# A change to a kernel

A Trainium2 kernel in raw Bass. Each change is traced through the code before it is run; then its result is given, and at the end why.

## The inputs

From the reference program:

~~~python
D_MODEL = 1024
BATCH = 1
SEQ = 128
DEPTH = 2
DEC_BATCH = 1
DEC_SEQ = 1024
PAST_LEN = 128
GRID_W = 64
EPS = 1e-6
D_A = 512
SHORT_K = 3
EMB_DIM = 33
FILT_ORDER = 64
DECAY_TARGET = 1e-2
FAST_DECAY_PCT = 0.3
SLOW_DECAY_PCT = 1.5
MIN_DECAY = math.log(DECAY_TARGET) / SLOW_DECAY_PCT
MAX_DECAY = math.log(DECAY_TARGET) / FAST_DECAY_PCT
N_HEADS_B = 8
Q_RANK = 256
KV_RANK = 256
NOPE_DIM = 64
ROPE_DIM = 32
V_DIM = 64
ROPE_BASE = 10000.0
D_B = N_HEADS_B * V_DIM
QK_DIM = NOPE_DIM + ROPE_DIM
ATTN_SCALE = 1.0 / math.sqrt(QK_DIM)
Q_BLOCK = 128
D_C = 1024
N_GROUPS_C = 8
G_C = D_C // N_GROUPS_C
N_EVEN = (DEPTH + 1) // 2
N_ODD = DEPTH // 2
IN_E = 4 * D_A + Q_RANK + KV_RANK + ROPE_DIM + D_B
SPLIT_E = [3 * D_A, 4 * D_A, 4 * D_A + Q_RANK, 4 * D_A + Q_RANK + KV_RANK, 4 * D_A + Q_RANK + KV_RANK + ROPE_DIM]
kernel_name = 'hybrid_hyena_mla_fnet_prefix_step'
~~~

The reference program's inputs, by name, type and shape:

~~~text
x_prompt: float32 [1, 128, 1024]
x_sample: float32 [1, 1024, 1024]
c: float32 [1, 1024]
cache_ckv: float32 [1, 1, 128, 256]
cache_krope: float32 [1, 1, 128, 32]
c_ctx: float32 [1024]
norm_g: float32 [2, 1024]
w_mod: float32 [2, 1024, 3072]
b_mod: float32 [2, 3072]
w_in_e: float32 [1, 1024, 3104]
conv_w: float32 [1, 3, 1536]
conv_b: float32 [1, 1536]
filt_w1: float32 [1, 33, 64]
filt_b1: float32 [1, 64]
filt_w2: float32 [1, 64, 64]
filt_b2: float32 [1, 64]
filt_w3: float32 [1, 64, 1024]
hyena_skip: float32 [1, 512]
q_norm_g: float32 [1, 256]
kv_norm_g: float32 [1, 256]
w_uq: float32 [1, 256, 768]
w_ukv: float32 [1, 256, 1024]
w_out_e: float32 [1, 1024, 1024]
w_in_o: float32 [1, 1024, 2048]
fnet_w: float32 [1, 8, 128, 128]
w_out_o: float32 [1, 1024, 1024]
final_g: float32 [1024]
~~~

## The kernel

This version passes the check below. Parts that the changes do not touch are left out, as marked.

~~~python
import math
from contextlib import ExitStack
import numpy as np
import concourse.bass as bass
from concourse import mybir
F32 = mybir.dt.float32
ALU = mybir.AluOpType
ACT = mybir.ActivationFunctionType
P = 128
D = 1024
KT = D // P
LS, LP = 1024, 128
TOK = LS + LP
NT = TOK // P
PROMPT = NT - 1
CHUNKS = [(0, 512), (512, 512), (1024, 128)]
EPS = 1e-6
DA = 512
CA = DA // P
BANDS = 16
EMB = 2 * BANDS + 1
FO = 64
HEADS, NOPE, ROPE, VD, RANK = 8, 64, 32, 64, 256
QK = NOPE + ROPE
SCALE = 1.0 / math.sqrt(QK)
PAST = 128
KEYS = PAST + LS
ALLKEYS = KEYS + LP
KS3 = KEYS // 3
GRID_W = 64
HALF = LS // 2
NK = HALF // P
GROUPS = 8
FQ = HALF // 2 + 2
LAT = 2 * RANK + ROPE
R_BMOD, R_NG, R_CW, R_CB, R_SKIP, R_ALL = 0, 48, 64, 100, 112, 116
MAGIC = 1.5 * 2.0 ** 23
TWO_PI_HI = 6.28125
TWO_PI_LO = float(np.float32(2 * math.pi - 6.28125))
PI_IN = 3.1415925
def build(nc, T):
    ctx = ExitStack()
    with ctx:
        def sb(name, width):
            return ctx.enter_context(nc.sbuf_tensor(name, [P, width], F32))
        def sem(name):
            return ctx.enter_context(nc.semaphore(name))
        def sems(name, n):
            return [sem(f"{name}{i}") for i in range(n)]
        def split(ap, a):
            return ap.rearrange("p (a b) -> p a b", a=a)
        H = sb("H", 18432)
        H2 = 9216
        SCR = sb("SCR", 9600)
        WR = sb("WR", 5120)
        VR = sb("VR", 5120)
        KR_ = sb("KEYS", 7424)
        bank = ctx.enter_context(nc.psum_tensor("bank", [P, 8, 512], F32))
        def banks(b, n, lo, hi):
            return bank[:, b:b + n, :].rearrange("p a n -> p (a n)")[:, lo:hi]
        ident = sb("ident", P)
# ... lines 62 to 66 left out
        cond = split(sb("cond", 16)[:, :], KT)
# ... lines 68 to 72 left out
        rope_q = sb("rope_q", LS)
# ... lines 74 to 88 left out
        nmax = sb("nmax", 2)
        rsum = sb("rsum", 2)
        rinv = sb("rinv", 2)
        wm = [split(H[:, 4096 * i:4096 * (i + 1)], KT) for i in range(2)]
        hT = split(H[:, 0:KT * TOK], KT)
        w_lat = split(H[:, H2:H2 + KT * LAT], KT)
        sd = H[:, 0:NT * 2 * DA].rearrange("p (t s n) -> p t s n", t=NT, s=2)
        zz = H[:, H2:H2 + NK * 4 * DA].rearrange("p (k q n) -> p k q n", k=NK, q=4)
        yT = split(H[:, 0:KT * TOK], KT)
# ... lines 98 to 119 left out
        qT = [SCR[:, TOK * i:TOK * (i + 1)] for i in range(2)]
        px = [SCR[:, TOK * (2 + i):TOK * (3 + i)] for i in range(2)]
        pT = [split(SCR[:, TOK * (4 + i):TOK * (5 + i)], NT) for i in range(2)]
        opair = split(SCR[:, TOK * 6:TOK * 7], NT)
        sgate = SCR[:, TOK * 7:TOK * 8]
        wr = [split(WR[:, 1024 * i:1024 * (i + 1)], KT) for i in range(5)]
        decay = split(WR[:, 0:NT * DA], NT)
        tf = [WR[:, 2048 * i:2048 * (i + 1)].rearrange("p (q n k) -> p q n k", q=4, n=NK) for i in range(2)]
        vf_in = [WR[:, TOK * i:TOK * (i + 1)] for i in range(2)]
        xg_in = [WR[:, TOK * (2 + i):TOK * (3 + i)] for i in range(2)]
        w_v = split(WR[:, 0:1024], 2)
        w_q = [split(WR[:, 1024 + 256 * i:1280 + 256 * i], 2) for i in range(2)]
        w_k = [split(WR[:, 1536 + 128 * i:1664 + 128 * i], 2) for i in range(2)]
        rtmp = WR[:, 1792:2304]
        csw = WR[:, 2048:2304]
        fw = WR[:, 2304:2432]
        gateb = split(WR[:, 2560:4608], 2)
# ... lines 137 to 140 left out
        vall = split(VR[:, :], 10)
# ... lines 142 to 145 left out
        cqT = split(KR_[:, 0:2304], 2)
        keysT = split(KR_[:, 2304:4864], 2)
        kT = [KR_[:, 4864 + 1280 * i:6144 + 1280 * i] for i in range(2)]
# ... lines 149 to 154 left out
        consts_made = sem("consts_made")
        vec_in, small_in, wlat_in, ckc_in = sem("vec_in"), sem("small_in"), sem("wlat_in"), sem("ckc_in")
        vec_T, cols_made, cond_made = sem("vec_T"), sem("cols_made"), sem("cond_made")
        wm_in, wm_used, mod_made = sems("wm_in", 2), sems("wm_used", 2), sem("mod_made")
        x_in = sems("x_in", NT)
        x_sq, x_rs, x_n = sem("x_sq"), sem("x_rs"), sem("x_n")
        x_T, h_act, h_dve = sem("x_T"), sem("h_act"), sem("h_dve")
# ... lines 162 to 174 left out
        ti_in, vf_in_s, xg_in_s, i_mm, i_done = sem("ti_in"), sems("vfr", 2), sems("xgr", 2), sem("i_mm"), sem("i_done")
        wv_in, wq_in, v_all_mm, v_all_cp = sem("wv_in"), sems("wq_in", 2), sem("v_all_mm"), sem("v_all_cp")
        dg_made, dg_mm, gb_cp = sem("dg_made"), sem("dg_mm"), sem("gb_cp")
        pj_mm, pj_q, pj_k = sem("pj_mm"), sem("pj_q"), sem("pj_k")
        rope1 = sem("rope1")
        s_mm, s_max, s_exp = sem("s_mm"), sem("s_max"), sem("s_exp")
        pt_mm = [sem("pt_mm0"), sem("pt_mm1"), sem("pt_mm2")]
        pt_cp = [sem("pt_cp0"), sem("pt_cp1"), sem("pt_cp2")]
        o_mm, o_cp = sem("o_mm"), sem("o_cp")
        ot_mm, ot_cp, sg_in = sem("ot_mm"), sem("ot_cp"), sem("sg_in")
        woe_in = sem("woe_in")
        g_mm, g_add = sem("g_mm"), sem("g_add")
        tl_in = sem("tl_in")
# ... lines 188 to 196 left out
            def __init__(self, eng, s):
                self.eng, self.s, self.n, self.i, self.per, self.k = eng, s, 0, None, 0, 0
            def loop(self, i, per):
                self.i, self.per, self.k = i, per, 0
            def end(self, trips):
                assert self.k == self.per, self.k
                self.n += trips * self.per
                self.i = None
# ... lines 205 to 213 left out
        def _(sp):
            sp.dma_start(vec_rows[0:R_ALL, :], T["vecs"]).then_inc(vec_in, 16)
            sp.dma_start(cond_rows[0:16, :], T["cond"]).then_inc(vec_in, 16)
            for i in range(2):
                sp.dma_start(wm[i], T["w_mod"][i]).then_inc(wm_in[i], 16)
            for t in range(4):
                sp.dma_start(xs[:, t, :], T["x_sample"][t * P:(t + 1) * P, :]).then_inc(x_in[t], 16)
            with sp.Fori(1, 6) as i:
                for s in range(2):
                    sp.wait_ge(wm_used[s], i)
                    sp.dma_start(wm[s].unsqueeze(1), T["w_mod"][bass.ds(i * 2 + s, 1)].rearrange("a p k n -> p a k n")).then_inc(wm_in[s], 16)
            for t in range(4, NT):
                src = T["x_prompt"] if t == PROMPT else T["x_sample"][t * P:(t + 1) * P, :]
                sp.dma_start(xs[:, t, :], src).then_inc(x_in[t], 16)
            sp.dma_start(w_lat, T["w_lat"]).then_inc(wlat_in, 16)
            smalls = [
                (lat_g[:, 0:RANK], T["qg"].partition_broadcast(P)), (lat_g[:, RANK:], T["kvg"].partition_broadcast(P)),
                (rope_t, T["rope_t"]), (rope_q[64:128, :], T["rope_q"]), (kro[:, 0, :], T["cache_krope"]),
# ... lines 232 to 274 left out
            for s in range(2):
                sp.dma_start(w_q[s], T["w_q"][s]).then_inc(wq_in[s], 16)
                sp.dma_start(w_k[s], T["w_k"][s]).then_inc(wq_in[s], 16)
            sp.dma_start(sgate, T["sp_g"][0]).then_inc(sg_in, 16)
            sp.dma_start(w_oe, T["w_oe"]).then_inc(woe_in, 16)
            with sp.Fori(1, HEADS // 2) as i:
                for s in range(2):
                    sp.wait_ge(pj_mm, i * 12 + (6 * s - 6))
                    sp.dma_start(w_q[s].unsqueeze(1), T["w_q"][bass.ds(i * 2 + s, 1)].rearrange("a p k n -> p a k n")).then_inc(wq_in[s], 16)
                    sp.dma_start(w_k[s].unsqueeze(1), T["w_k"][bass.ds(i * 2 + s, 1)].rearrange("a p k n -> p a k n")).then_inc(wq_in[s], 16)
                sp.wait_ge(ot_cp, i * 3)
                sp.dma_start(sgate.unsqueeze(1), T["sp_g"][bass.ds(i, 1)].rearrange("a p n -> p a n")).then_inc(sg_in, 16)
            sp.wait_ge(ot_cp, 3 * HEADS // 2)
            for t in range(NT):
                src = T["x_prompt"] if t == PROMPT else T["x_sample"][t * P:(t + 1) * P, :]
                sp.dma_start(xs[:, t, :], src).then_inc(x_in[t], 16)
            for d, s in ((tl, T["tl"]), (cg, T["cg"]), (tlp, T["tlp"])):
                sp.dma_start(d, s).then_inc(tl_in, 16)
# ... lines 293 to 313 left out
        def _(pe):
            def product(out, pairs):
                for n, (l, r) in enumerate(pairs):
                    last = nc.tensor.matmul(out, l, r, start=(n == 0), stop=(n == len(pairs) - 1))
                return last
            pe.wait_ge(consts_made, 3)
            pe.wait_ge(vec_in, 32)
            nc.tensor.transpose(bank[:, 7, 0:R_ALL], vec_rows[0:R_ALL, :], ident[0:R_ALL, 0:R_ALL])
            nc.tensor.transpose(bank[:, 7, P:P + 16], cond_rows[0:16, :], ident[0:16, 0:16]).then_inc(vec_T, 1)
            pe.wait_ge(cond_made, 1)
            with pe.Fori(0, 6) as i:
                for s in range(2):
                    pe.wait_ge(wm_in[s], i * 16 + 16)
                    for q in range(4):
                        for k in range(KT):
                            last = nc.tensor.matmul(bank[:, 0, bass.ds(i * 16 + (s * 8 + q * 2), 2)], wm[s][:, k, q * P:(q + 1) * P],
                                                    cond[:, k, :], start=(k == 0), stop=(k == KT - 1))
                    last.then_inc(wm_used[s], 1)
            def layer_input_T(l, src):
                e = 0
                for ch, (_, width) in enumerate(CHUNKS):
                    tiles = range(4 * ch, 4 * ch + width // P)
                    pe.wait_ge(x_n, NT * l + tiles[-1] + 1)
                    for k in range(KT):
                        if e >= 6:
                            pe.wait_ge((h_act, h_dve)[e % 2], 12 * l + (e - 6) // 2 + 1)
                        for n, t in enumerate(tiles):
                            last = nc.tensor.transpose(bank[:, 1 + e % 6, n * P:(n + 1) * P], src[:, t, k * P:(k + 1) * P], ident[:, :])
                        last.then_inc(x_T, 1)
                        e += 1
# ... lines 344 to 457 left out
            def gate_rows(l):
                for n in range(4):
                    pe.wait_ge(dg_made, 4 * l + n + 1)
                    nc.tensor.matmul(bank[:, 6, :], ones[:, :], diag.rearrange("p a b -> p (a b)"), start=True, stop=True).then_inc(dg_mm, 1)
                pe.wait_ge(gb_cp, 4 * l + 4)
            gate_rows(0)
            with pe.Fori(0, HEADS // 2) as i:
                for s in range(2):
                    pe.wait_ge(wq_in[s], i * 32 + 32)
                    steps = [(w_q[s], cqT, a, w, P) for a, w in CHUNKS] + [(w_k[s], keysT, a, w, NOPE) for a, w in ((0, 512), (512, 512), (1024, 256))]
                    for n, (wt, src, a, w, m) in enumerate(steps):
                        if n >= 2:
                            pe.wait_ge(pj_q if n < 5 else pj_k, i * 6 + (3 * s + (n - 1 if n < 5 else 1)))
                        last = product(bank[0:m, 6 + n % 2, 0:w], [(wt[:, k, 0:m], src[:, k, a:a + w]) for k in range(2)])
                        last.then_inc(pj_mm, 1)
                    pe.wait_ge(pj_k, i * 6 + 3 * (s + 1))
                    if s:
                        pe.wait_ge(o_cp, i * 18 + 9)
                    def scores(t):
                        if t >= 2:
                            pe.wait_ge(o_cp, i * 18 + (9 * s + t - 1))
                        b0 = 3 * (t % 2)
                        q = qT[s][0:QK, t * P:(t + 1) * P]
                        if t < PROMPT:
                            for n in range(3):
                                last = nc.tensor.matmul(bank[:, b0 + n, 0:KS3], q, kT[s][0:QK, n * KS3:(n + 1) * KS3], start=True, stop=True)
                        else:
                            last = nc.tensor.matmul(bank[:, b0, 0:P], q, kT[s][0:QK, KEYS:ALLKEYS], start=True, stop=True)
                        last.then_inc(s_mm, 1)
                    scores(0)
                    for t in range(NT):
                        if t + 1 < NT:
                            scores(t + 1)
                        pe.wait_ge(s_exp, i * 18 + (9 * s + t + 1))
                        parts = ((0, 4), (4, 4), (8, 1)) if t < PROMPT else ((0, 1),)
                        for n, (a, m) in enumerate(parts):
                            u = 8 * s + t
                            if n == 2:
                                pe.wait_ge(pt_cp[0], i * 18 + (9 * s + t + 1))
                            elif t > 0:
                                pe.wait_ge(pt_cp[(2, 1)[n]], i * 16 + u)
                            for m_ in range(m):
                                last = nc.tensor.transpose(bank[:, 6 + n % 2, m_ * P:(m_ + 1) * P], px[t % 2][:, (a + m_) * P:(a + m_ + 1) * P], ident[:, :])
                            last.then_inc(pt_mm[n], 1)
                        pe.wait_ge(pt_cp[0], i * 18 + (9 * s + t + 1))
                        o = bank[:, 3 * (t % 2) + 2, KS3:KS3 + VD]
                        v0 = i * (2 * VD) + s * VD
                        if t < PROMPT:
                            for kt in range(9):
                                if kt == 4:
                                    pe.wait_ge(pt_cp[1], i * 16 + (u + 1))
                                if kt == 8:
                                    pe.wait_ge(pt_cp[2], i * 16 + (u + 1))
                                last = nc.tensor.matmul(o, pT[t % 2][:, kt, :], vall[:, kt, bass.ds(v0, VD)], start=(kt == 0), stop=(kt == 8))
                        else:
                            last = nc.tensor.matmul(o, pT[t % 2][:, 0, :], vall[:, 9, bass.ds(v0, VD)], start=True, stop=True)
                        last.then_inc(o_mm, 1)
                pe.wait_ge(o_cp, i * 18 + 18)
                for n, (a, w) in enumerate(CHUNKS):
                    if n == 2:
                        pe.wait_ge(ot_cp, i * 3 + 1)
                    for m_ in range(w // P):
                        last = nc.tensor.transpose(bank[:, 6 + n % 2, m_ * P:(m_ + 1) * P], opair[:, 4 * n + m_, :], ident[:, :])
                    last.then_inc(ot_mm, 1)
                pe.wait_ge(ot_cp, i * 3 + 3)
            def out_product(l, act_T, w_o, w_sem):
                pe.wait_ge(w_sem, 16)
                for t in range(NT):
                    if t >= 2:
                        pe.wait_ge(g_add, NT * l + t - 1)
                    for j in range(2):
                        last = product(bank[:, 2 * (t % 2) + j, :], [(act_T[:, k, t * P:(t + 1) * P], w_o[:, k, j * 512:(j + 1) * 512]) for k in range(KT)])
                    last.then_inc(g_mm, 1)
# ... lines 531 to 576 left out
        def _(act):
            act.wait_ge(vec_T, 1)
            nc.scalar.activation(cond.rearrange("p k g -> p g k"), split(bank[:, 7, P:P + 16], 2), ACT.Silu).then_inc(cond_made, 1)
            def squares(l, src, ready):
                for t in range(NT):
                    ready(t)
                    if t >= 2:
                        act.wait_ge(x_sq, NT * l + t - 1)
                    nc.scalar.activation(junk[t % 2], src[:, t, :], ACT.Square, accum_out=ssq[:, NT * l + t:NT * l + t + 1]).then_inc(x_sq, 1)
            def layer_input(l):
                for e in range(0, 24, 2):
                    ch, k = divmod(e, KT)
                    a, w = CHUNKS[ch]
                    grp = ch // 2
                    act.wait_ge(x_T, 24 * l + e + 1)
                    nc.scalar.activation(hT[:, k, a:a + w], bank[:, 1 + e % 6, 0:w], ACT.Identity, scale=gsc[:, 8 * l + k, grp:grp + 1],
                                         bias=modc[:, 24 * l + k, grp:grp + 1]).then_inc(h_act, 1)
            squares(0, xs, lambda t: act.wait_ge(x_in[t], 16))
            act.wait_ge(mod_made, 2)
            layer_input(0)
            act.wait_ge(l_T, 1)
            nc.scalar.copy(keysT[:, :, 0:P], split(bank[:, 6, 0:2 * P], 2)).then_inc(l_cp, 1)
            for t in range(NT + 1):
                if t < NT:
# ... lines 601 to 615 left out
            def spill(c, ready, n, buf, dst, s):
                act.wait_ge(ready, c + n)
                act.dma_start(T[dst][bass.ds(c, 1)].rearrange("a p n -> p a n"), buf.unsqueeze(1)).then_inc(s, 16)
# ... lines 619 to 663 left out
            nc.scalar.copy(ks[:, 0:2, :], bank[:, 0:2, :])
            nc.scalar.copy(vs[:, 0:2, :], bank[:, 2:4, :]).then_inc(k_cp, 1)
            for t in range(10):
                act.wait_ge(v_all_mm, t + 1)
                nc.scalar.copy(vall[:, t, :], bank[:, 6 + t % 2, :]).then_inc(v_all_cp, 1)
            with act.Fori(0, HEADS // 2) as i:
                for s in range(2):
                    for n, (a, w) in enumerate(((0, 512), (512, 512), (1024, 256))):
                        act.wait_ge(pj_mm, i * 12 + (6 * s + 4 + n))
                        nc.scalar.copy(kT[s][0:NOPE, a:a + w], bank[0:NOPE, 6 + (n + 1) % 2, 0:w]).then_inc(pj_k, 1)
                    def exps(t):
                        act.wait_ge(s_max, i * 18 + (9 * s + t + 1))
                        b0 = 3 * (t % 2)
                        src, dst = (bank[:, b0:b0 + 3, 0:KS3], split(px[t % 2], 3)) if t < PROMPT else (bank[:, b0, 0:P], px[t % 2][:, 0:P])
                        nc.scalar.activation(dst, src, ACT.Exp, scale=SCALE, bias=nmax[:, t % 2:t % 2 + 1],
                                             accum_out=rsum[:, t % 2:t % 2 + 1]).then_inc(s_exp, 1)
                    exps(0)
                    for t in range(NT):
                        act.wait_ge(pt_mm[0], i * 18 + (9 * s + t + 1))
                        nt = 4 if t < PROMPT else 1
                        nc.scalar.copy(pT[t % 2][:, 0:nt, :], split(bank[:, 6, 0:nt * P], nt)).then_inc(pt_cp[0], 1)
                        if t < PROMPT:
                            act.wait_ge(pt_mm[2], i * 16 + (8 * s + t + 1))
                            nc.scalar.copy(pT[t % 2][:, 8, :], bank[:, 6, 0:P]).then_inc(pt_cp[2], 1)
                        if t + 1 < NT:
                            exps(t + 1)
            squares(1, xs, lambda t: act.wait_ge(g_add, t + 1))
            layer_input(1)
            with act.Fori(0, GROUPS) as g:
                act.wait_ge(csw_mm, g + 1)
                nc.scalar.copy(csw[:, :], bank[:, 7, 0:256]).then_inc(csw_cp, 1)
                act.wait_ge(u_mm, g + 1)
                nc.scalar.copy(uT, banks(0, 3, 0, TOK)).then_inc(u_cp, 1)
                act.wait_ge(gt_mm, g + 1)
                nc.scalar.activation(sg, banks(3, 3, 0, TOK), ACT.Silu).then_inc(gt_cp, 1)
# ... lines 699 to 706 left out
        def _(dve):
            link = Chain(dve, dve_done)
            tscal, stt, tt_ = nc.vector.tensor_scalar, nc.vector.scalar_tensor_tensor, nc.vector.tensor_tensor
            dve.wait_ge(vec_T, 1)
            dve.wait_ge(cond_made, 1)
            link(nc.vector.tensor_copy(col[:, :], bank[:, 7, 0:R_ALL]))
            dve.wait_ge(wm_used[1], 6)
            nc.vector.tensor_tensor(modc, split(bank[:, 0, 0:96], 48), col[:, R_BMOD:R_BMOD + 48].unsqueeze(2).broadcast_to([P, 48, 2]),
                                    ALU.add).then_inc(mod_made, 1)
            dve.wait_ge(mod_made, 1)
            for l in range(2):
                last = stt(gsc[:, 8 * l:8 * l + 8, :], modc[:, 24 * l + 8:24 * l + 16, :], 1.0,
# ... lines 719 to 724 left out
            def layer_input(l):
                for e in range(1, 24, 2):
                    ch, k = divmod(e, KT)
                    a, w = CHUNKS[ch]
                    grp = ch // 2
                    dve.wait_ge(x_T, 24 * l + e + 1)
                    tscal(hT[:, k, a:a + w], bank[:, 1 + e % 6, 0:w], gsc[:, 8 * l + k, grp:grp + 1], modc[:, 24 * l + k, grp:grp + 1],
                          ALU.mult, ALU.add).then_inc(h_dve, 1)
# ... lines 733 to 835 left out
            def gate_rows(l):
                for n in range(4):
                    grp, h = divmod(n, 2)
                    if n:
                        dve.wait_ge(dg_mm, 4 * l + n)
                    for a in range(4):
                        last = tscal(diag[:, a, :], ident[:, :], modc[:, 24 * l + 16 + 4 * h + a, grp:grp + 1], None, ALU.mult)
                    last.then_inc(dg_made, 1)
                    dve.wait_ge(dg_mm, 4 * l + n + 1)
                    nc.vector.tensor_copy(gateb[:, grp, h * 512:(h + 1) * 512], bank[:, 6, :]).then_inc(gb_cp, 1)
            dve.wait_ge(i_done, CA)
            gate_rows(0)
            with dve.Fori(0, HEADS // 2) as i:
                link.loop(i, 4 + 2 * NT * 2)
                for s in range(2):
                    for n, (a, w) in enumerate(CHUNKS):
                        dve.wait_ge(pj_mm, i * 12 + (6 * s + 1 + n))
                        b = 6 + n % 2
                        if n < 2:
                            if n:
                                dve.wait_ge(pj_q, i * 6 + (3 * s + 1))
                            nc.vector.tensor_copy(qT[s][0:NOPE, a:a + w], bank[0:NOPE, b, 0:w])
                            tt_(qT[s][64:96, a:a + w], bank[64:96, b, 0:w], rope_q[64:96, a:a + w], ALU.mult)
                            link(tt_(rtmp[64:96, 0:w], bank[96:128, b, 0:w], rope_q[96:128, a:a + w], ALU.mult))
                            tt_(qT[s][64:96, a:a + w], qT[s][64:96, a:a + w], rtmp[64:96, 0:w], ALU.add).then_inc(pj_q, 1)
                        else:
                            nc.vector.tensor_copy(qT[s][0:QK, a:a + w], bank[0:QK, b, 0:w]).then_inc(pj_q, 1)
                    def maxima(t):
                        dve.wait_ge(s_mm, i * 18 + (9 * s + t + 1))
                        b0, m = 3 * (t % 2), t % 2
                        src = bank[:, b0:b0 + 3, 0:KS3] if t < PROMPT else bank[:, b0, 0:P]
                        link(nc.vector.tensor_reduce(amax[:, m:m + 1], src, mybir.AxisListType.XY if t < PROMPT else mybir.AxisListType.X, ALU.max))
                        tscal(nmax[:, m:m + 1], amax[:, m:m + 1], -SCALE, None, ALU.mult).then_inc(s_max, 1)
                    maxima(0)
                    for t in range(NT):
                        if t < PROMPT:
                            dve.wait_ge(pt_mm[1], i * 16 + (8 * s + t + 1))
                            nc.vector.tensor_copy(pT[t % 2][:, 4:8, :], split(bank[:, 7, :], 4)).then_inc(pt_cp[1], 1)
                        if t + 1 < NT:
                            maxima(t + 1)
                        m = t % 2
                        dve.wait_ge(s_exp, i * 18 + (9 * s + t + 1))
                        link(nc.vector.reciprocal(rinv[:, m:m + 1], rsum[:, m:m + 1]))
                        dve.wait_ge(o_mm, i * 18 + (9 * s + t + 1))
                        tscal(opair[:, t, s * VD:(s + 1) * VD], bank[:, 3 * m + 2, KS3:KS3 + VD], rinv[:, m:m + 1], None, ALU.mult).then_inc(o_cp, 1)
                dve.wait_ge(sg_in, i * 16 + 16)
                for n, (a, w) in enumerate(CHUNKS):
                    dve.wait_ge(ot_mm, i * 3 + (n + 1))
                    tt_(yT[:, bass.ds(i + CA, 1), a:a + w].rearrange("p a n -> p (a n)"), bank[:, 6 + n % 2, 0:w], sgate[:, a:a + w], ALU.mult).then_inc(ot_cp, 1)
            link.end(HEADS // 2)
            def residual(l):
                for t in range(NT):
                    grp = int(t == PROMPT)
                    if l == 0:
                        dve.wait_ge(x_in[t], 32)
                    dve.wait_ge(g_mm, NT * l + t + 1)
                    b = 2 * (t % 2)
                    gy = resid_tmp(t)
                    link(tt_(split(gy, 2), bank[:, b:b + 2, :], split(gateb[:, grp, :], 2), ALU.mult))
                    tt_(xs[:, t, :], xs[:, t, :], gy, ALU.add).then_inc(g_add, 1)
# ... lines 896 to 926 left out
        def _(pool):
            link = Chain(pool, pool_done)
            link(nc.gpsimd.memset(ident[:, :], 0.0))
            nc.gpsimd.affine_select(out=ident[:, :], in_=ident[:, :], compare_op=ALU.not_equal, fill=1.0, base=0,
                                    pattern=[[-1, P]], channel_multiplier=1).then_inc(consts_made, 1)
            nc.gpsimd.memset(ones[:, :], 1.0).then_inc(consts_made, 1)
            nc.gpsimd.memset(half_neg[:, :], -0.5).then_inc(consts_made, 1)
            pool.wait_ge(consts_made, 3)
            def inverse_root(dst, src, n, width):
                link(nc.gpsimd.tensor_scalar(src, src, 1.0 / n, EPS, ALU.mult, ALU.add))
                return nc.gpsimd.tensor_tensor(dst, src, half_neg[:, 0:width], ALU.pow)
            def row_norms(l):
                for t in range(NT):
                    a = NT * l + t
                    pool.wait_ge(x_sq, a + 1)
                    inverse_root(rstd[:, a:a + 1], ssq[:, a:a + 1], D, 1).then_inc(x_rs, 1)
            row_norms(0)
            for t in range(NT):
                pool.wait_ge(l_sq, t + 1)
                inverse_root(rstd2[:, 2 * t:2 * t + 2], ssq2[:, 2 * t:2 * t + 2], RANK, 2).then_inc(l_rs, 1)
            for t in range(NT):
                pool.wait_ge(fh_abs, t + 1)
                nc.gpsimd.tensor_tensor(sd[:, t, 0, :], f_h[t % 2][:, 0, :], f_h[t % 2][:, 1, :], ALU.add)
                nc.gpsimd.tensor_tensor(sd[:, t, 1, :], f_h[t % 2][:, 0, :], f_h[t % 2][:, 1, :], ALU.subtract).then_inc(sd_made, 1)
            pool.wait_ge(sp_g, 16 * (CA + 1))
            for kt in range(NK):
                pool.wait_ge(k_cp, kt + 1)
                nc.gpsimd.tensor_tensor(kp[:, 0:2, :], ks[:, 0:2, :], ks[:, 2:4, :], ALU.add)
                nc.gpsimd.tensor_tensor(kp[:, 2:4, :], ks[:, 0:2, :], ks[:, 2:4, :], ALU.subtract).then_inc(kp_made, 1)
            row_norms(1)
            row_norms(2)
def tables():
    f = np.float32
# ... lines 960 to 968 left out
    zs, ds = positions(LS)
# ... lines 970 to 990 left out
    both = np.stack([cos, sin])
# ... lines 992 to 1032 left out
OUTS = {"y_prompt": (LP, D), "y_sample": (LS, D), "state_ckv": (LP, RANK), "state_krope": (LP, ROPE)}
SPILLS = ("sp_v", "sp_x", "sp_g")
def kernel(**inputs):
# ... lines 1036 to 1039 left out
    T = {n: nc.dram_tensor(f"{n}_in", a.shape, F32, kind="ExternalInput").ap() for n, a in arrays.items()}
    for n, shape in OUTS.items():
        T[n] = nc.dram_tensor(f"{n}_out", shape, F32, kind="ExternalOutput").ap()
    for n in SPILLS:
        T[n] = nc.dram_tensor(f"{n}_rows", (CA, P, TOK), F32, kind="Internal").ap()
# ... lines 1045 to 1049 left out
~~~

## The check

Each version is built for the chip and then run in the instruction-level simulator with its race detector on. The run must end, and the outputs must be finite and agree with the reference within bounds. A version can fail by a data race, a semaphore race, a deadlock, NaN or inf, wrong values, a read of memory that it has not written, or a refusal by the build. The simulator fills memory that was never written with NaN and refuses most reads of bytes that still belong to an earlier tile.

## Change 1, to the kernel above

~~~diff
--- before.py
+++ after.py
@@ -89,7 +89,8 @@
         nmax = sb("nmax", 2)
         rsum = sb("rsum", 2)
         rinv = sb("rinv", 2)
-        wm = [split(H[:, 4096 * i:4096 * (i + 1)], KT) for i in range(2)]
+        wm = [split(H[:, 4096 * i:4096 * (i + 1)], KT) for i in range(4)]
+        mod_rows = KR_[0:2, 0:6 * D]
         hT = split(H[:, 0:KT * TOK], KT)
         w_lat = split(H[:, H2:H2 + KT * LAT], KT)
         sd = H[:, 0:NT * 2 * DA].rearrange("p (t s n) -> p t s n", t=NT, s=2)
@@ -120,8 +121,8 @@
         qT = [SCR[:, TOK * i:TOK * (i + 1)] for i in range(2)]
         px = [SCR[:, TOK * (2 + i):TOK * (3 + i)] for i in range(2)]
         pT = [split(SCR[:, TOK * (4 + i):TOK * (5 + i)], NT) for i in range(2)]
-        opair = split(SCR[:, TOK * 6:TOK * 7], NT)
-        sgate = SCR[:, TOK * 7:TOK * 8]
+        sgate = SCR[:, TOK * 6:TOK * 7]
+        vpair = split(SCR[:, TOK * 7:TOK * 7 + 10 * P], 10)
         wr = [split(WR[:, 1024 * i:1024 * (i + 1)], KT) for i in range(5)]
         decay = split(WR[:, 0:NT * DA], NT)
         tf = [WR[:, 2048 * i:2048 * (i + 1)].rearrange("p (q n k) -> p q n k", q=4, n=NK) for i in range(2)]
@@ -130,7 +131,7 @@
         w_v = split(WR[:, 0:1024], 2)
         w_q = [split(WR[:, 1024 + 256 * i:1280 + 256 * i], 2) for i in range(2)]
         w_k = [split(WR[:, 1536 + 128 * i:1664 + 128 * i], 2) for i in range(2)]
-        rtmp = WR[:, 1792:2304]
+        rtmp = WR[:, 1792:2176]
         csw = WR[:, 2048:2304]
         fw = WR[:, 2304:2432]
         gateb = split(WR[:, 2560:4608], 2)
@@ -155,7 +156,8 @@
         consts_made = sem("consts_made")
         vec_in, small_in, wlat_in, ckc_in = sem("vec_in"), sem("small_in"), sem("wlat_in"), sem("ckc_in")
         vec_T, cols_made, cond_made = sem("vec_T"), sem("cols_made"), sem("cond_made")
-        wm_in, wm_used, mod_made = sems("wm_in", 2), sems("wm_used", 2), sem("mod_made")
+        wm_in, wm_used, mod_made = sems("wm_in", 4), sems("wm_used", 4), sem("mod_made")
+        mr_cp, mod_T = sem("mr_cp"), sem("mod_T")
         x_in = sems("x_in", NT)
         x_sq, x_rs, x_n = sem("x_sq"), sem("x_rs"), sem("x_n")
         x_T, h_act, h_dve = sem("x_T"), sem("h_act"), sem("h_dve")
@@ -176,12 +178,10 @@
         wv_in, wq_in, v_all_mm, v_all_cp = sem("wv_in"), sems("wq_in", 2), sem("v_all_mm"), sem("v_all_cp")
         dg_made, dg_mm, gb_cp = sem("dg_made"), sem("dg_mm"), sem("gb_cp")
         pj_mm, pj_q, pj_k = sem("pj_mm"), sem("pj_q"), sem("pj_k")
-        rope1 = sem("rope1")
-        s_mm, s_max, s_exp = sem("s_mm"), sem("s_max"), sem("s_exp")
-        pt_mm = [sem("pt_mm0"), sem("pt_mm1"), sem("pt_mm2")]
-        pt_cp = [sem("pt_cp0"), sem("pt_cp1"), sem("pt_cp2")]
-        o_mm, o_cp = sem("o_mm"), sem("o_cp")
-        ot_mm, ot_cp, sg_in = sem("ot_mm"), sem("ot_cp"), sem("sg_in")
+        v_pair, pads_made = sem("v_pair"), sem("pads_made")
+        s_mm, s_max, s_exp, p_norm = sem("s_mm"), sem("s_max"), sem("s_exp"), sem("p_norm")
+        pt_mm_a, pt_mm_d, pt_cp_a, pt_cp_d = sem("pt_mm_a"), sem("pt_mm_d"), sem("pt_cp_a"), sem("pt_cp_d")
+        o_mm, o_cp, sg_in = sem("o_mm"), sem("o_cp"), sem("sg_in")
         woe_in = sem("woe_in")
         g_mm, g_add = sem("g_mm"), sem("g_add")
         tl_in = sem("tl_in")
@@ -214,17 +214,19 @@
         def _(sp):
             sp.dma_start(vec_rows[0:R_ALL, :], T["vecs"]).then_inc(vec_in, 16)
             sp.dma_start(cond_rows[0:16, :], T["cond"]).then_inc(vec_in, 16)
-            for i in range(2):
+            for i in range(4):
                 sp.dma_start(wm[i], T["w_mod"][i]).then_inc(wm_in[i], 16)
             for t in range(4):
                 sp.dma_start(xs[:, t, :], T["x_sample"][t * P:(t + 1) * P, :]).then_inc(x_in[t], 16)
-            with sp.Fori(1, 6) as i:
-                for s in range(2):
+            with sp.Fori(1, 3) as i:
+                for s in range(4):
                     sp.wait_ge(wm_used[s], i)
-                    sp.dma_start(wm[s].unsqueeze(1), T["w_mod"][bass.ds(i * 2 + s, 1)].rearrange("a p k n -> p a k n")).then_inc(wm_in[s], 16)
+                    sp.dma_start(wm[s].unsqueeze(1), T["w_mod"][bass.ds(i * 4 + s, 1)].rearrange("a p k n -> p a k n")).then_inc(wm_in[s], 16)
             for t in range(4, NT):
                 src = T["x_prompt"] if t == PROMPT else T["x_sample"][t * P:(t + 1) * P, :]
                 sp.dma_start(xs[:, t, :], src).then_inc(x_in[t], 16)
+            for s in range(2, 4):
+                sp.wait_ge(wm_used[s], 3)
             sp.dma_start(w_lat, T["w_lat"]).then_inc(wlat_in, 16)
             smalls = [
                 (lat_g[:, 0:RANK], T["qg"].partition_broadcast(P)), (lat_g[:, RANK:], T["kvg"].partition_broadcast(P)),
@@ -279,12 +281,12 @@
             sp.dma_start(w_oe, T["w_oe"]).then_inc(woe_in, 16)
             with sp.Fori(1, HEADS // 2) as i:
                 for s in range(2):
-                    sp.wait_ge(pj_mm, i * 12 + (6 * s - 6))
+                    sp.wait_ge(pj_mm, i * 14 + (7 * s - 7))
                     sp.dma_start(w_q[s].unsqueeze(1), T["w_q"][bass.ds(i * 2 + s, 1)].rearrange("a p k n -> p a k n")).then_inc(wq_in[s], 16)
                     sp.dma_start(w_k[s].unsqueeze(1), T["w_k"][bass.ds(i * 2 + s, 1)].rearrange("a p k n -> p a k n")).then_inc(wq_in[s], 16)
-                sp.wait_ge(ot_cp, i * 3)
+                sp.wait_ge(o_cp, i * 18)
                 sp.dma_start(sgate.unsqueeze(1), T["sp_g"][bass.ds(i, 1)].rearrange("a p n -> p a n")).then_inc(sg_in, 16)
-            sp.wait_ge(ot_cp, 3 * HEADS // 2)
+            sp.wait_ge(o_cp, NT * HEADS)
             for t in range(NT):
                 src = T["x_prompt"] if t == PROMPT else T["x_sample"][t * P:(t + 1) * P, :]
                 sp.dma_start(xs[:, t, :], src).then_inc(x_in[t], 16)
@@ -321,14 +323,16 @@
             nc.tensor.transpose(bank[:, 7, 0:R_ALL], vec_rows[0:R_ALL, :], ident[0:R_ALL, 0:R_ALL])
             nc.tensor.transpose(bank[:, 7, P:P + 16], cond_rows[0:16, :], ident[0:16, 0:16]).then_inc(vec_T, 1)
             pe.wait_ge(cond_made, 1)
-            with pe.Fori(0, 6) as i:
-                for s in range(2):
+            pe.sem_inc(mr_cp, 4)
+            with pe.Fori(0, 3) as i:
+                for s in range(4):
                     pe.wait_ge(wm_in[s], i * 16 + 16)
-                    for q in range(4):
-                        for k in range(KT):
-                            last = nc.tensor.matmul(bank[:, 0, bass.ds(i * 16 + (s * 8 + q * 2), 2)], wm[s][:, k, q * P:(q + 1) * P],
-                                                    cond[:, k, :], start=(k == 0), stop=(k == KT - 1))
-                    last.then_inc(wm_used[s], 1)
+                    pe.wait_ge(mr_cp, i * 4 + (s + 1))
+                    product(bank[0:2, s, :], [(cond[:, k, :], wm[s][:, k, :]) for k in range(KT)]).then_inc(wm_used[s], 1)
+            pe.wait_ge(mr_cp, 16)
+            for n in range(48):
+                last = nc.tensor.transpose(bank[:, 0, 2 * n:2 * n + 2], mod_rows[:, n * P:(n + 1) * P], ident[0:2, 0:2])
+            last.then_inc(mod_T, 1)
             def layer_input_T(l, src):
                 e = 0
                 for ch, (_, width) in enumerate(CHUNKS):
@@ -461,65 +465,72 @@
                     nc.tensor.matmul(bank[:, 6, :], ones[:, :], diag.rearrange("p a b -> p (a b)"), start=True, stop=True).then_inc(dg_mm, 1)
                 pe.wait_ge(gb_cp, 4 * l + 4)
             gate_rows(0)
+            pe.wait_ge(pads_made, 1)
             with pe.Fori(0, HEADS // 2) as i:
                 for s in range(2):
-                    pe.wait_ge(wq_in[s], i * 32 + 32)
-                    steps = [(w_q[s], cqT, a, w, P) for a, w in CHUNKS] + [(w_k[s], keysT, a, w, NOPE) for a, w in ((0, 512), (512, 512), (1024, 256))]
-                    for n, (wt, src, a, w, m) in enumerate(steps):
-                        if n >= 2:
-                            pe.wait_ge(pj_q if n < 5 else pj_k, i * 6 + (3 * s + (n - 1 if n < 5 else 1)))
-                        last = product(bank[0:m, 6 + n % 2, 0:w], [(wt[:, k, 0:m], src[:, k, a:a + w]) for k in range(2)])
-                        last.then_inc(pj_mm, 1)
-                    pe.wait_ge(pj_k, i * 6 + 3 * (s + 1))
-                    if s:
-                        pe.wait_ge(o_cp, i * 18 + 9)
+                    def project(s, steps):
+                        for n in steps:
+                            if n == 0:
+                                pe.wait_ge(wq_in[s], i * 32 + 32)
+                            if n == 6:
+                                pe.wait_ge(pj_q, i * 6 + (3 * s + 1))
+                            wt, src, m = (w_q[s], cqT, P) if n < 3 else (w_k[s], keysT, NOPE)
+                            a = KS3 * (n % 3) if n < 6 else KEYS
+                            w = KS3 if n < 6 else P
+                            product(bank[0:m, (3, 4, 5, 1, 2, 0, 3)[n], 0:w], [(wt[:, k, 0:m], src[:, k, a:a + w]) for k in range(2)]).then_inc(pj_mm, 1)
                     def scores(t):
                         if t >= 2:
-                            pe.wait_ge(o_cp, i * 18 + (9 * s + t - 1))
+                            pe.wait_ge(s_exp, i * 18 + (9 * s + t - 1))
                         b0 = 3 * (t % 2)
-                        q = qT[s][0:QK, t * P:(t + 1) * P]
+                        q = qT[s][:, t * P:(t + 1) * P]
                         if t < PROMPT:
                             for n in range(3):
-                                last = nc.tensor.matmul(bank[:, b0 + n, 0:KS3], q, kT[s][0:QK, n * KS3:(n + 1) * KS3], start=True, stop=True)
+                                last = nc.tensor.matmul(bank[:, b0 + n, 0:KS3], q, kT[s][:, n * KS3:(n + 1) * KS3], start=True, stop=True)
                         else:
-                            last = nc.tensor.matmul(bank[:, b0, 0:P], q, kT[s][0:QK, KEYS:ALLKEYS], start=True, stop=True)
+                            last = nc.tensor.matmul(bank[:, b0, 0:P], q, kT[s][:, KEYS:ALLKEYS], start=True, stop=True)
                         last.then_inc(s_mm, 1)
+                    def probs_T(t):
+                        u = 9 * s + t
+                        pe.wait_ge(p_norm, i * 18 + (u + 1))
+                        pe.wait_ge(pt_cp_a, i * 18 + u)
+                        for n in range(6 if t < PROMPT else 1):
+                            last = nc.tensor.transpose(bank[:, 6 + n // 3, n % 3 * P:(n % 3 + 1) * P], px[t % 2][:, n * P:(n + 1) * P], ident[:, :])
+                        last.then_inc(pt_mm_a, 1)
+                        if t < PROMPT:
+                            for n in range(6, 9):
+                                last = nc.tensor.transpose(bank[:, 3 * (t % 2) + n - 6, KS3:KS3 + P], px[t % 2][:, n * P:(n + 1) * P], ident[:, :])
+                            last.then_inc(pt_mm_d, 1)
+                    def outputs(t):
+                        u = 9 * s + t
+                        pe.wait_ge(pt_cp_a, i * 18 + (u + 1))
+                        pe.wait_ge(o_cp, i * 18 + (u - 1 if t >= 2 else 9 * s))
+                        o = bank[:, 6 + t % 2, KS3:KS3 + P]
+                        if t < PROMPT:
+                            pe.wait_ge(pt_cp_d, i * 16 + (8 * s + t + 1))
+                            last = product(o, [(vpair[:, kt, :], pT[t % 2][:, kt, :]) for kt in range(9)])
+                        else:
+                            last = product(o, [(vpair[:, 9, :], pT[t % 2][:, 0, :])])
+                        last.then_inc(o_mm, 1)
+                    if s == 0:
+                        project(0, range(7))
+                        pe.wait_ge(v_pair, i + 1)
+                    pe.wait_ge(pj_q, i * 6 + 3 * (s + 1))
+                    pe.wait_ge(pj_k, i * 8 + 4 * (s + 1))
                     scores(0)
                     for t in range(NT):
                         if t + 1 < NT:
                             scores(t + 1)
-                        pe.wait_ge(s_exp, i * 18 + (9 * s + t + 1))
-                        parts = ((0, 4), (4, 4), (8, 1)) if t < PROMPT else ((0, 1),)
-                        for n, (a, m) in enumerate(parts):
-                            u = 8 * s + t
-                            if n == 2:
-                                pe.wait_ge(pt_cp[0], i * 18 + (9 * s + t + 1))
-                            elif t > 0:
-                                pe.wait_ge(pt_cp[(2, 1)[n]], i * 16 + u)
-                            for m_ in range(m):
-                                last = nc.tensor.transpose(bank[:, 6 + n % 2, m_ * P:(m_ + 1) * P], px[t % 2][:, (a + m_) * P:(a + m_ + 1) * P], ident[:, :])
-                            last.then_inc(pt_mm[n], 1)
-                        pe.wait_ge(pt_cp[0], i * 18 + (9 * s + t + 1))
-                        o = bank[:, 3 * (t % 2) + 2, KS3:KS3 + VD]
-                        v0 = i * (2 * VD) + s * VD
-                        if t < PROMPT:
-                            for kt in range(9):
-                                if kt == 4:
-                                    pe.wait_ge(pt_cp[1], i * 16 + (u + 1))
-                                if kt == 8:
-                                    pe.wait_ge(pt_cp[2], i * 16 + (u + 1))
-                                last = nc.tensor.matmul(o, pT[t % 2][:, kt, :], vall[:, kt, bass.ds(v0, VD)], start=(kt == 0), stop=(kt == 8))
-                        else:
-                            last = nc.tensor.matmul(o, pT[t % 2][:, 0, :], vall[:, 9, bass.ds(v0, VD)], start=True, stop=True)
-                        last.then_inc(o_mm, 1)
-                pe.wait_ge(o_cp, i * 18 + 18)
-                for n, (a, w) in enumerate(CHUNKS):
-                    if n == 2:
-                        pe.wait_ge(ot_cp, i * 3 + 1)
-                    for m_ in range(w // P):
-                        last = nc.tensor.transpose(bank[:, 6 + n % 2, m_ * P:(m_ + 1) * P], opair[:, 4 * n + m_, :], ident[:, :])
-                    last.then_inc(ot_mm, 1)
-                pe.wait_ge(ot_cp, i * 3 + 3)
+                        if s == 0 and t == NT - 1:
+                            project(1, range(0, 3))
+                        probs_T(t)
+                        if t:
+                            outputs(t - 1)
+                    if s == 0:
+                        project(1, range(3, 5))
+                    outputs(NT - 1)
+                    if s == 0:
+                        project(1, range(5, 7))
+            pe.wait_ge(o_cp, NT * HEADS)
             def out_product(l, act_T, w_o, w_sem):
                 pe.wait_ge(w_sem, 16)
                 for t in range(NT):
@@ -591,6 +602,10 @@
                     act.wait_ge(x_T, 24 * l + e + 1)
                     nc.scalar.activation(hT[:, k, a:a + w], bank[:, 1 + e % 6, 0:w], ACT.Identity, scale=gsc[:, 8 * l + k, grp:grp + 1],
                                          bias=modc[:, 24 * l + k, grp:grp + 1]).then_inc(h_act, 1)
+            with act.Fori(0, 3) as i:
+                for s in range(4):
+                    act.wait_ge(wm_used[s], i + 1)
+                    nc.scalar.copy(mod_rows[:, bass.ds(i * 2048 + s * 512, 512)], bank[0:2, s, :]).then_inc(mr_cp, 1)
             squares(0, xs, lambda t: act.wait_ge(x_in[t], 16))
             act.wait_ge(mod_made, 2)
             layer_input(0)
@@ -667,10 +682,13 @@
                 act.wait_ge(v_all_mm, t + 1)
                 nc.scalar.copy(vall[:, t, :], bank[:, 6 + t % 2, :]).then_inc(v_all_cp, 1)
             with act.Fori(0, HEADS // 2) as i:
+                def keys(s):
+                    for n in range(4):
+                        act.wait_ge(pj_mm, i * 14 + (7 * s + 4 + n))
+                        a, w = KS3 * n, KS3 if n < 3 else P
+                        nc.scalar.copy(kT[s][0:NOPE, a:a + w], bank[0:NOPE, (1, 2, 0, 3)[n], 0:w]).then_inc(pj_k, 1)
+                keys(0)
                 for s in range(2):
-                    for n, (a, w) in enumerate(((0, 512), (512, 512), (1024, 256))):
-                        act.wait_ge(pj_mm, i * 12 + (6 * s + 4 + n))
-                        nc.scalar.copy(kT[s][0:NOPE, a:a + w], bank[0:NOPE, 6 + (n + 1) % 2, 0:w]).then_inc(pj_k, 1)
                     def exps(t):
                         act.wait_ge(s_max, i * 18 + (9 * s + t + 1))
                         b0 = 3 * (t % 2)
@@ -679,14 +697,16 @@
                                              accum_out=rsum[:, t % 2:t % 2 + 1]).then_inc(s_exp, 1)
                     exps(0)
                     for t in range(NT):
-                        act.wait_ge(pt_mm[0], i * 18 + (9 * s + t + 1))
-                        nt = 4 if t < PROMPT else 1
-                        nc.scalar.copy(pT[t % 2][:, 0:nt, :], split(bank[:, 6, 0:nt * P], nt)).then_inc(pt_cp[0], 1)
+                        u = 9 * s + t
+                        act.wait_ge(pt_mm_a, i * 18 + (u + 1))
+                        act.wait_ge(o_mm, i * 18 + (u - 1 if t >= 2 else 9 * s))
                         if t < PROMPT:
-                            act.wait_ge(pt_mm[2], i * 16 + (8 * s + t + 1))
-                            nc.scalar.copy(pT[t % 2][:, 8, :], bank[:, 6, 0:P]).then_inc(pt_cp[2], 1)
-                        if t + 1 < NT:
+                            nc.scalar.copy(pT[t % 2][:, 0:6, :].rearrange("p (a b) n -> p a (b n)", a=2), bank[:, 6:8, 0:KS3]).then_inc(pt_cp_a, 1)
                             exps(t + 1)
+                        else:
+                            nc.scalar.copy(pT[t % 2][:, 0, :], bank[:, 6, 0:P]).then_inc(pt_cp_a, 1)
+                    if s == 0:
+                        keys(1)
             squares(1, xs, lambda t: act.wait_ge(g_add, t + 1))
             layer_input(1)
             with act.Fori(0, GROUPS) as g:
@@ -710,7 +730,7 @@
             dve.wait_ge(vec_T, 1)
             dve.wait_ge(cond_made, 1)
             link(nc.vector.tensor_copy(col[:, :], bank[:, 7, 0:R_ALL]))
-            dve.wait_ge(wm_used[1], 6)
+            dve.wait_ge(mod_T, 1)
             nc.vector.tensor_tensor(modc, split(bank[:, 0, 0:96], 48), col[:, R_BMOD:R_BMOD + 48].unsqueeze(2).broadcast_to([P, 48, 2]),
                                     ALU.add).then_inc(mod_made, 1)
             dve.wait_ge(mod_made, 1)
@@ -846,42 +866,55 @@
             dve.wait_ge(i_done, CA)
             gate_rows(0)
             with dve.Fori(0, HEADS // 2) as i:
-                link.loop(i, 4 + 2 * NT * 2)
+                link.loop(i, 2 * (3 + 2 * NT))
+                nc.vector.tensor_copy(vpair, vall[:, :, bass.ds(i * P, P)]).then_inc(v_pair, 1)
+                def queries(s):
+                    for n in range(3):
+                        dve.wait_ge(pj_mm, i * 14 + (7 * s + 1 + n))
+                        b, a = 3 + n, KS3 * n
+                        w = min(KS3, LS - a)
+                        if n:
+                            dve.wait_ge(pj_q, i * 6 + (3 * s + n))
+                        nc.vector.tensor_copy(qT[s][0:NOPE, a:a + KS3], bank[0:NOPE, b, 0:KS3])
+                        if w < KS3:
+                            nc.vector.tensor_copy(qT[s][64:96, a + w:a + KS3], bank[64:96, b, w:KS3])
+                        tt_(qT[s][64:96, a:a + w], bank[64:96, b, 0:w], rope_q[64:96, a:a + w], ALU.mult)
+                        link(tt_(rtmp[64:96, 0:w], bank[96:128, b, 0:w], rope_q[96:128, a:a + w], ALU.mult))
+                        tt_(qT[s][64:96, a:a + w], qT[s][64:96, a:a + w], rtmp[64:96, 0:w], ALU.add).then_inc(pj_q, 1)
+                queries(0)
                 for s in range(2):
-                    for n, (a, w) in enumerate(CHUNKS):
-                        dve.wait_ge(pj_mm, i * 12 + (6 * s + 1 + n))
-                        b = 6 + n % 2
-                        if n < 2:
-                            if n:
-                                dve.wait_ge(pj_q, i * 6 + (3 * s + 1))
-                            nc.vector.tensor_copy(qT[s][0:NOPE, a:a + w], bank[0:NOPE, b, 0:w])
-                            tt_(qT[s][64:96, a:a + w], bank[64:96, b, 0:w], rope_q[64:96, a:a + w], ALU.mult)
-                            link(tt_(rtmp[64:96, 0:w], bank[96:128, b, 0:w], rope_q[96:128, a:a + w], ALU.mult))
-                            tt_(qT[s][64:96, a:a + w], qT[s][64:96, a:a + w], rtmp[64:96, 0:w], ALU.add).then_inc(pj_q, 1)
-                        else:
-                            nc.vector.tensor_copy(qT[s][0:QK, a:a + w], bank[0:QK, b, 0:w]).then_inc(pj_q, 1)
                     def maxima(t):
                         dve.wait_ge(s_mm, i * 18 + (9 * s + t + 1))
                         b0, m = 3 * (t % 2), t % 2
                         src = bank[:, b0:b0 + 3, 0:KS3] if t < PROMPT else bank[:, b0, 0:P]
                         link(nc.vector.tensor_reduce(amax[:, m:m + 1], src, mybir.AxisListType.XY if t < PROMPT else mybir.AxisListType.X, ALU.max))
                         tscal(nmax[:, m:m + 1], amax[:, m:m + 1], -SCALE, None, ALU.mult).then_inc(s_max, 1)
+                    def norm(t):
+                        m, w = t % 2, KEYS if t < PROMPT else P
+                        dve.wait_ge(s_exp, i * 18 + (9 * s + t + 1))
+                        link(nc.vector.reciprocal(rinv[:, m:m + 1], rsum[:, m:m + 1]))
+                        tscal(px[m][:, 0:w], px[m][:, 0:w], rinv[:, m:m + 1], None, ALU.mult).then_inc(p_norm, 1)
+                    def outputs(t):
+                        dve.wait_ge(o_mm, i * 18 + (9 * s + t + 1))
+                        r, a = slice(s * VD, (s + 1) * VD), t * P
+                        tt_(yT[r, bass.ds(i + CA, 1), a:a + P].rearrange("p a n -> p (a n)"), bank[r, 6 + t % 2, KS3:KS3 + P], sgate[r, a:a + P], ALU.mult).then_inc(o_cp, 1)
                     maxima(0)
+                    norm(0)
+                    dve.wait_ge(sg_in, i * 16 + 16)
                     for t in range(NT):
                         if t < PROMPT:
-                            dve.wait_ge(pt_mm[1], i * 16 + (8 * s + t + 1))
-                            nc.vector.tensor_copy(pT[t % 2][:, 4:8, :], split(bank[:, 7, :], 4)).then_inc(pt_cp[1], 1)
-                        if t + 1 < NT:
                             maxima(t + 1)
-                        m = t % 2
-                        dve.wait_ge(s_exp, i * 18 + (9 * s + t + 1))
-                        link(nc.vector.reciprocal(rinv[:, m:m + 1], rsum[:, m:m + 1]))
-                        dve.wait_ge(o_mm, i * 18 + (9 * s + t + 1))
-                        tscal(opair[:, t, s * VD:(s + 1) * VD], bank[:, 3 * m + 2, KS3:KS3 + VD], rinv[:, m:m + 1], None, ALU.mult).then_inc(o_cp, 1)
-                dve.wait_ge(sg_in, i * 16 + 16)
-                for n, (a, w) in enumerate(CHUNKS):
-                    dve.wait_ge(ot_mm, i * 3 + (n + 1))
-                    tt_(yT[:, bass.ds(i + CA, 1), a:a + w].rearrange("p a n -> p (a n)"), bank[:, 6 + n % 2, 0:w], sgate[:, a:a + w], ALU.mult).then_inc(ot_cp, 1)
+                            u = 9 * s + t
+                            dve.wait_ge(pt_mm_d, i * 16 + (8 * s + t + 1))
+                            dve.wait_ge(o_mm, i * 18 + (u - 1 if t >= 2 else 9 * s))
+                            nc.vector.tensor_copy(pT[t % 2][:, 6:9, :], bank[:, 3 * (t % 2):3 * (t % 2) + 3, KS3:KS3 + P]).then_inc(pt_cp_d, 1)
+                        if t:
+                            outputs(t - 1)
+                        if t < PROMPT:
+                            norm(t + 1)
+                            if s == 0 and t == PROMPT - 1:
+                                queries(1)
+                    outputs(PROMPT)
             link.end(HEADS // 2)
             def residual(l):
                 for t in range(NT):
@@ -953,6 +986,10 @@
                 pool.wait_ge(k_cp, kt + 1)
                 nc.gpsimd.tensor_tensor(kp[:, 0:2, :], ks[:, 0:2, :], ks[:, 2:4, :], ALU.add)
                 nc.gpsimd.tensor_tensor(kp[:, 2:4, :], ks[:, 0:2, :], ks[:, 2:4, :], ALU.subtract).then_inc(kp_made, 1)
+            pool.wait_ge(i_done, CA)
+            for m in (qT[0], qT[1], kT[0], kT[1]):
+                link(nc.gpsimd.memset(m[QK:P, :], 0.0))
+            pool.sem_inc(pads_made, 1)
             row_norms(1)
             row_norms(2)
 def tables():
~~~

### Trace

1. The hunks, in order.
- `wm` goes from two to four slots of `H` (0..16384). `mod_rows = KR_[0:2, 0:6144]` is new.
- `opair` goes. `sgate` moves to SCR 6912..8064, and `vpair` takes SCR 8064..9344. `rtmp` shrinks to 384 columns.
- Semaphores: `mr_cp`, `mod_T`, `v_pair`, `pads_made`, `p_norm`, `pt_mm_a/d` and `pt_cp_a/d` are new; `ot_*` and `rope1` go.
- SP: four-slot weight loop, waits before `w_lat`, new counts 14, 7 and 18.
- PE modulation: [2,512] products in banks 0..3, then 48 transposes into bank 0.
- PE attention: projections in banks 3,4,5,1,2,0,3; probability transposes in banks 6,7 and in columns 384:512 of the score banks; output product in columns 384:512 of bank 6 or 7.
- ACT: row copies, `keys(s)`, one six-block copy of `pT`.
- DVE: `vpair` copy, `queries`, `norm`, `outputs`.
- Pool: zeroes partitions 96:128 of `qT` and `kT`.

2. Modulation counts. PE adds 4 to `mr_cp`. Trip 0 waits for 1..4, which is met. Trip 1, s=0 waits for 5, which is the first ACT copy, of bank 0. Trip 2, s=3 waits for 12, the copy of bank 3 from trip 1. The final wait is 16 = 4+12. ACT increments only after `wm_used`, which PE raises after its own addition, so the two sources are ordered. DMA: `wm_in[s]` reaches 16, 32, 48, and refills wait `wm_used[s]` >= 1, 2. This closes.

3. Modulation values. Chunk 4i+s goes to columns 2048i+512s, and transpose n fills bank 0 columns 2n, 2n+1. The old column was 16i+8s+2q with n = 4(2i+s)+q, the same. The shapes [2,128] and `ident[0:2,0:2]` are legal. Bank 0 was last read before `mr_cp` 16. Closed.

4. Does `w_lat` (9216..13568) hit `wm[2]` and `wm[3]` (8192..16384)? `sp.wait_ge(wm_used[s], 3)` for s=2,3 precedes the load. Closed. Whether an early small load shares KR_ with `mod_rows`, or a late reader shares SCR with the new `sgate`, lies in left-out lines.

5. Projection counts. Seven `pj_mm` per head, 14 per pair. SP at i=1 waits 7 for slot 0 and 14 for slot 1, the last products of those heads. `pj_q` is 3 per head and `pj_k` is 4. ACT waits 4..7 and reads banks 1,2,0,3, as the tuple has them. Product 6 reuses bank 3 after `pj_q` >= 6i+3s+1, which follows the DVE reads of product 0. Closed.

6. `queries`: starts 0, 384, 768; the last has w = min(384, 256) = 256. Columns 1024:1152 take an unrotated copy of partitions 64:96, the prompt case as before. `rtmp` needs 384 and has 384. The `Chain` count is 3+9+9 = 21 per head, matching `2 * (3 + 2 * NT)` = 42. Closed.

7. Padding. Scores now contract over 128 partitions. Pool writes zeros to 96:128 of all four tiles, each memset linked, then raises `pads_made`; PE waits for it. Partitions 64:96 of `kT` hold the rope rows as before. Closed, apart from unseen aliases that `i_done` guards.

8. Output form. `vpair.T @ pT` gives [128 value columns, 128 queries], and rows s*64..s*64+63 belong to the head. Probabilities are normalised before the transpose, so no later scale is missing. `yT` rows match the old transposed `opair`. Values are right.

9. Deadlock? PE trip t: `scores(t+1)`, `probs_T(t)`, `outputs(t-1)`. DVE trip t: `maxima(t+1)`, copy of t, `outputs(t-1)`, `norm(t+1)`. ACT trip t: copy of t, `exps(t+1)`. `scores(t+1)` needs exp t-1, and `probs_T(t)` needs norm t from DVE trip t-1. At t=7 DVE runs `queries(1)` after `norm(8)`; PE issues products 0..2 at t=8 before anything that needs DVE later. No cycle.

10. SBUF reuse. ACT rewrites `pT[t % 2]` after `o_mm` >= 18i+u-1, which is output t-2. `px` is rewritten by `exps(t+1)` after `pt_mm_a` of t, and PE's matmuls complete in order, so the transposes of t-1 are done. `vpair` is rewritten after DVE waited for all 18 outputs. Closed.

11. PSUM by bank. In `probs_T(0)`, PE writes blocks 6..8 to banks 0,1,2, columns 384:512, and raises `pt_mm_d`. DVE then issues `tensor_copy(pT[0][:, 6:9, :], bank[:, 0:3, KS3:KS3 + P])`. On trip 1 PE first issues `scores(2)` into banks 0,1,2, columns 0:384. Its wait is `s_exp` >= 18i+9s+1, exp 0, already met because `p_norm` of tile 0 needed it. Is there a wait for `pt_cp_d` of tile 0? It stands only in `outputs(0)`, which comes after `scores(2)` and `probs_T(1)`. So a PE write and a DVE read of the same banks and all four quadrants are unordered, and both become ready when the transposes end.

12. Bytes are disjoint, but does that help? The Trainium skill's PSUM page says two engines in one bank and quadrant collide even at disjoint columns, with wrong data and an error, and that the guard must be by bank. The old line was `pe.wait_ge(o_cp, i * 18 + (9 * s + t - 1))`; exp t-2 had already been waited for there, so that wait held only the bank, not bytes. The change replaced it with `s_exp`. Likewise `dve.wait_ge(cond_made, 1)` before DVE reads bank 7 separates two readers at disjoint columns.

13. More such pairs. `outputs(0)` on trip 1 writes bank 6, columns 384:512, after `probs_T(1)`, while ACT reads `bank[:, 6:8, 0:KS3]` of tile 1; it waits only `pt_cp_a` of tile 0. DVE's `outputs` read of bank 6 can meet the same ACT copy. At t=8 `project(1, range(0, 3))` writes banks 3,4,5 while DVE may still read tile 7's blocks there. A middle trip, t=4, repeats the first: `scores(5)` into banks 3..5 against the copy of tile 3.

14. Weighing. Counts, values and byte-level hazards close. The first fault met is `scores(2)` against the DVE copy of tile 0 in banks 0..2, at the first pair's first head, and it recurs at nearly every tile. The doubt is whether the detector judges by bank or only by bytes; by bytes the riskiest access would be the `pT` rewrite, which the `o_mm` waits close. The forecast is a PSUM bank conflict, reported as a race.

Verdict before the run: it fails with a data race (chance of passing: 42 in 100).

### Result

The version failed with a data race.

~~~text
PsumBankConflict: PSUM bank conflict (core 0): DVE READ(bank) and the earlier PE WRITE(bank) both use PSUM bank 0, partitions 0-31, and nothing orders them: the earlier instruction is PE instruction #1216 and engine DVE is only synchronized with PE instructions through #1215.
Prior Instruction I-1282 :  PE Matmult wait:S[s_exp]>=R[PE_tmp_1268] out=[dt.float32@bank_set:[[4096, 128], [1, 384]]] in=[dt.float32@KEYS_set+4864:[[7424, 128], [1, 384]], dt.float32@SCR_set+256:[[9600, 128], [1, 128]]] start_tensor_calc=True stop_tensor_calc=True tile_size=(128, 128) tile_position=(0, 0) 
Current Instruction I-3462 : DVE TensorCopy wait:S[o_mm]>=R[DVE_tmp_3429] out=[dt.float32@SCR_set+5376:[[9600, 128], [1, 384]]] in=[dt.float32@bank_set+384:[[4096, 128], [512, 3], [1, 128]]]  update:S[pt_cp_d]++1
~~~

## Trying a fix

Step 11. The prior Matmult, I-1282, PE #1216, reads SCR+256: `scores(2)`, block 0. The current TensorCopy, I-3462, writes SCR+5376: tile 0's `pT[0]` blocks. DVE knows PE only through #1215. `scores` needs `pt_cp_d`; step 13's two other PE writes need bank waits too.

~~~diff
--- before.py
+++ after.py
@@ -482,4 +482,5 @@
                         if t >= 2:
                             pe.wait_ge(s_exp, i * 18 + (9 * s + t - 1))
+                            pe.wait_ge(pt_cp_d, i * 16 + (8 * s + t - 1))
                         b0 = 3 * (t % 2)
                         q = qT[s][:, t * P:(t + 1) * P]
@@ -503,5 +504,5 @@
                     def outputs(t):
                         u = 9 * s + t
-                        pe.wait_ge(pt_cp_a, i * 18 + (u + 1))
+                        pe.wait_ge(pt_cp_a, i * 18 + (u + (2 if t < PROMPT else 1)))
                         pe.wait_ge(o_cp, i * 18 + (u - 1 if t >= 2 else 9 * s))
                         o = bank[:, 6 + t % 2, KS3:KS3 + P]
@@ -522,4 +523,5 @@
                             scores(t + 1)
                         if s == 0 and t == NT - 1:
+                            pe.wait_ge(pt_cp_d, i * 16 + 8)
                             project(1, range(0, 3))
                         probs_T(t)
~~~

Scores wait for the copy two tiles back, the next queries for tile 7's, and each output product for ACT's copy of the following tile. That last wait also orders ACT's copy before DVE's output read; `p_norm` orders the reverse reuse. The new risk is deadlock, but every awaited copy needs only PE work issued earlier. No sampled count exceeds its increments. Left-out aliases, or wrong values that the bank error hid, remain possible. Chance of passing: 86 in 100.

The patched version passed the check.

The run confirms that the three bank waits together pass without deadlock; the wait in `scores` is the one that orders the reported pair. The patched version was not run on a chip, and neither hunk for step 13's pairs was tested alone. "each output product for ACT's copy of the following tile" misses tile 8, which waits for its own. Tile 7's wait exceeds its bank's need: tile 8's copy reads bank 6, its output uses bank 7.

## Why change 1 failed

The deciding rule, in both the message and the Trainium skill's PSUM page, is that two engines must be ordered per bank and quadrant, disjoint columns or not. Before the change, `o_cp` for tile t-2 guarded the score banks. The page measured TensorE writes against VectorE reads raising the error with wrong data, so on a chip the copy could read wrong values if the two overlap; this version was not run there.

The trace in hindsight. Step 11 decided it and named the exact pair; step 12 supplied the rule and the old guard.

Step 13 is false in "it waits only `pt_cp_a` of tile 0": `outputs(0)` also waits for `o_cp` >= 18i+9s and for `pt_cp_d` of tile 0. None of these waits for ACT's copy of tile 1, so its conflict stands in the code, though no run reported it.

The result settles step 14's doubt: the detector judges by bank. The patched version also orders step 13's other pairs: `outputs(t)` waits for ACT's copy of tile t+1 before it writes, which puts DVE's read of that output after the copy too, and `pe.wait_ge(pt_cp_d, i * 16 + 8)` precedes `project(1, range(0, 3))`.

Steps 4 and 7 left aliases to left-out lines.

To carry over. When a change replaces a wait on the last reader of a PSUM bank by a wait on a different reader, or puts new data in a bank's spare columns, list every engine's reads and writes of that bank and check that any two by different engines are ordered, two reads included, by bank and quadrant rather than by column.
